# PE warm-up matmuls and the first contents of PSUM bank 7, ahead of the retention state readout for the decode samples

A Trainium2 kernel in raw Bass, reviewed for correctness before it was run.

## The reference

~~~python
import math
import jax
import jax.numpy as jnp
from jax import lax
import numpy as np
D_MODEL = 1024
BATCH = 1
SEQ = 256
DEPTH = 1
DEC_BATCH = 8
DEC_SEQ = 1
PAST_LEN = 2048
PAGE_SIZE = 128
A_GROUPS = ((128, 1), (512, 4), (2048, 16))
N_A_GROUPS = len(A_GROUPS)
A_HEADS = 8
A_HEAD_DIM = 64
A_ROT_DIM = A_HEAD_DIM // 4
A_BAND = 128
A_SCALE = A_HEAD_DIM ** -0.5
ROPE_THETA = 500000.0
R_HEADS = 4
R_QK_DIM = D_MODEL // R_HEADS
R_V_DIM = 2 * R_QK_DIM
R_CHUNK = 128
R_THETA = 10000.0
D_FF = ((8 * D_MODEL // 3 + 127) // 128) * 128
EPS = 1e-6
NEG = -1e30
A_QKV_W = N_A_GROUPS * A_HEADS * A_HEAD_DIM
R_QK_W = R_HEADS * R_QK_DIM
R_V_W = R_HEADS * R_V_DIM
SPLIT_SIZES = (A_QKV_W, A_QKV_W, A_QKV_W, R_QK_W, R_QK_W, R_V_W, R_V_W, D_MODEL, D_MODEL)
SPLIT_POINTS = tuple(sum(SPLIT_SIZES[:i + 1]) for i in range(len(SPLIT_SIZES) - 1))
D_IN = sum(SPLIT_SIZES)
kernel_name = 'hybrid_dilated_retention_macaron_step'
def _rmsnorm(x, g):
    xf = x.astype(jnp.float32)
    y = xf * lax.rsqrt(jnp.mean(xf * xf, axis=-1, keepdims=True) + EPS)
    return (y * g.astype(jnp.float32)).astype(x.dtype)
def _rms_plain(x):
    xf = x.astype(jnp.float32)
    return xf * lax.rsqrt(jnp.mean(xf * xf, axis=-1, keepdims=True) + EPS)
def _half_ffn(x, g, w_in, w_out):
    h = _rmsnorm(x, g)
    a, b = jnp.split(h @ w_in, 2, axis=-1)
    return x + (0.5 * ((jax.nn.silu(a) * b) @ w_out)).astype(x.dtype)
def _partial_rope(x, pos):
    half = A_ROT_DIM // 2
    inv = ROPE_THETA ** (-jnp.arange(half, dtype=jnp.float32) / half)
    ang = pos.astype(jnp.float32)[:, None] * inv[None, :]
    cos = jnp.cos(ang)[:, None, :]
    sin = jnp.sin(ang)[:, None, :]
    xf = x.astype(jnp.float32)
    x1 = xf[..., :half]
    x2 = xf[..., half:A_ROT_DIM]
    out = jnp.concatenate([x1 * cos - x2 * sin, x2 * cos + x1 * sin, xf[..., A_ROT_DIM:]], axis=-1)
    return out.astype(x.dtype)
def _retention_rotary(x, pos):
    half = x.shape[-1] // 2
    inv = 1.0 / (R_THETA ** jnp.linspace(0.0, 1.0, half, dtype=jnp.float32))
    ang = pos.astype(jnp.float32)[:, None] * inv[None, :]
    cos = jnp.cos(ang)[:, None, :]
    sin = jnp.sin(ang)[:, None, :]
    xf = x.astype(jnp.float32).reshape(x.shape[:-1] + (half, 2))
    xe, xo = xf[..., 0], xf[..., 1]
    out = jnp.stack([xe * cos - xo * sin, xo * cos + xe * sin], axis=-1).reshape(x.shape)
    return out.astype(x.dtype)
def _dilated_prompt(q, k, v, dil):
    B, S, H, E = q.shape
    L = S // dil
    N = B * dil
    nb = -(-L // A_BAND)
    Lp = nb * A_BAND
    def fold(t):
        return t.reshape(B, L, dil, H, E).transpose(0, 2, 1, 3, 4).reshape(N, L, H, E)
    def band(t):
        tp = jnp.pad(t, ((0, 0), (A_BAND, Lp - L), (0, 0), (0, 0))).reshape(N, nb + 1, A_BAND, H, E)
        return jnp.concatenate([tp[:, :-1], tp[:, 1:]], axis=2)
    qb = jnp.pad(fold(q), ((0, 0), (0, Lp - L), (0, 0), (0, 0))).reshape(N, nb, A_BAND, H, E)
    kb = band(fold(k))
    vb = band(fold(v))
    s = jnp.einsum('nbqhe,nbkhe->nbhqk', qb, kb, preferred_element_type=jnp.float32)
    qi = jnp.arange(A_BAND)[:, None]
    kc = jnp.arange(2 * A_BAND)[None, :]
    dist = qi - kc + A_BAND
    kpos = jnp.arange(nb)[:, None, None] * A_BAND + kc[None] - A_BAND
    mask = (dist >= 0) & (dist <= A_BAND) & (kpos >= 0)
    s = jnp.where(mask[None, :, None], s, NEG)
    lse = jax.nn.logsumexp(s, axis=-1)
    p = jnp.exp(s - lse[..., None])
    o = jnp.einsum('nbhqk,nbkhe->nbqhe', p, vb.astype(jnp.float32))
    o = o.reshape(N, Lp, H, E)[:, :L]
    lse = lse.transpose(0, 1, 3, 2).reshape(N, Lp, H)[:, :L]
    def unfold(t):
        perm = (0, 2, 1) + tuple(range(3, t.ndim + 1))
        return t.reshape((B, dil, L) + t.shape[2:]).transpose(perm).reshape((B, S) + t.shape[2:])
    return unfold(o), unfold(lse)
def _dilated_step(q, k, v, buf, window, dil):
    T = q.shape[1]
    wb = buf.shape[1]
    kv = jnp.concatenate([buf, jnp.stack([k, v], axis=2).astype(buf.dtype)], axis=1)
    nk = window // dil + 1
    cidx = wb + jnp.arange(T)[:, None] - dil * jnp.arange(nk)[None, :]
    valid = cidx >= 0
    g = kv[:, jnp.maximum(cidx, 0)]
    s = jnp.einsum('bthe,btjhe->bthj', q, g[:, :, :, 0], preferred_element_type=jnp.float32)
    s = jnp.where(valid[None, :, None, :], s, NEG)
    lse = jax.nn.logsumexp(s, axis=-1)
    p = jnp.exp(s - lse[..., None])
    o = jnp.einsum('bthj,btjhe->bthe', p, g[:, :, :, 1].astype(jnp.float32))
    return o, lse, kv[:, T:]
def _combine_groups(outs, lses):
    w = jax.nn.softmax(jnp.stack(lses, axis=0), axis=0)
    return jnp.sum(w[..., None] * jnp.stack(outs, axis=0), axis=0)
def _retention(q, k, v, s0, chunk):
    B, T, H, Dk = q.shape
    Dv = v.shape[-1]
    n = T // chunk
    log_g = jnp.log(1.0 - 2.0 ** (-5.0 - jnp.arange(H, dtype=jnp.float32)))
    i = jnp.arange(chunk, dtype=jnp.float32)
    diff = i[:, None] - i[None, :]
    causal = diff >= 0
    dmat = jnp.where(causal[None], jnp.exp(jnp.where(causal, diff, 0.0)[None] * log_g[:, None, None]), 0.0)
    q_dec = jnp.exp((i[:, None] + 1.0) * log_g[None, :])
    k_dec = jnp.exp((chunk - 1.0 - i)[:, None] * log_g[None, :])
    s_dec = jnp.exp(chunk * log_g)
    def blocks(t):
        return t.astype(jnp.float32).reshape(B, n, chunk, H, t.shape[-1]).transpose(1, 0, 2, 3, 4)
    def step(state, qkv):
        qc, kc, vc = qkv
        a = jnp.einsum('bihd,bjhd->bhij', qc, kc) * dmat[None]
        o = (jnp.einsum('bhij,bjhe->bihe', a, vc)
             + jnp.einsum('bihd,bhde->bihe', qc, state) * q_dec[None, :, :, None])
        state = state * s_dec[None, :, None, None] + jnp.einsum('bjhd,bjhe->bhde', kc * k_dec[None, :, :, None], vc)
        return state, o
    s_fin, o = lax.scan(step, s0.astype(jnp.float32), (blocks(q), blocks(k), blocks(v)))
    return o.transpose(1, 0, 2, 3, 4).reshape(B, T, H, Dv), s_fin
def _block(x, pos, attend_a, s0, p):
    (ffn1_norm, ffn1_in, ffn1_out, mix_norm, w_in, a_q_norm, a_k_norm,
     w_pa, w_pb, w_o, ffn2_norm, ffn2_in, ffn2_out) = p
    B, T, _ = x.shape
    x = _half_ffn(x, ffn1_norm, ffn1_in, ffn1_out)
    h = _rmsnorm(x, mix_norm)
    qa, ka, va, qr, kr, vr, gr, ga, gb = jnp.split(h @ w_in, SPLIT_POINTS, axis=-1)
    ha = (B, T, N_A_GROUPS * A_HEADS, A_HEAD_DIM)
    g5 = (B, T, N_A_GROUPS, A_HEADS, A_HEAD_DIM)
    qa = (_partial_rope(_rmsnorm(qa.reshape(ha), a_q_norm), pos) * A_SCALE).reshape(g5)
    ka = _partial_rope(_rmsnorm(ka.reshape(ha), a_k_norm), pos).reshape(g5)
    va = va.reshape(g5)
    oa, kv_new = attend_a(qa, ka, va)
    qr = _retention_rotary(qr.reshape(B, T, R_HEADS, R_QK_DIM), pos)
    kr = _retention_rotary(kr.reshape(B, T, R_HEADS, R_QK_DIM), pos) * (R_QK_DIM ** -0.5)
    vr = vr.reshape(B, T, R_HEADS, R_V_DIM)
    chunk = R_CHUNK if T % R_CHUNK == 0 else T
    orr, s_new = _retention(qr, kr, vr, s0, chunk)
    ob = _rms_plain(orr).reshape(B, T, R_V_W) * jax.nn.silu(gr.astype(jnp.float32))
    m = (jax.nn.sigmoid(ga.astype(jnp.float32)) * (oa.reshape(B, T, A_HEADS * A_HEAD_DIM) @ w_pa)
         + jax.nn.sigmoid(gb.astype(jnp.float32)) * (ob @ w_pb))
    x = x + (m @ w_o).astype(x.dtype)
    x = _half_ffn(x, ffn2_norm, ffn2_in, ffn2_out)
    return x, kv_new, s_new
def _attend_prompt(qa, ka, va):
    T = qa.shape[1]
    outs, lses, kv = [], [], []
    for g, (win, dil) in enumerate(A_GROUPS):
        o, l = _dilated_prompt(qa[:, :, g], ka[:, :, g], va[:, :, g], dil)
        outs.append(o)
        lses.append(l)
        keep = min(win, T)
        kv.append(jnp.stack([ka[:, T - keep:, g], va[:, T - keep:, g]], axis=2))
    return _combine_groups(outs, lses), kv
def _attend_sample(bufs):
    def attend(qa, ka, va):
        outs, lses, kv = [], [], []
        for g, (win, dil) in enumerate(A_GROUPS):
            o, l, nb = _dilated_step(qa[:, :, g], ka[:, :, g], va[:, :, g], bufs[g], win, dil)
            outs.append(o)
            lses.append(l)
            kv.append(nb)
        return _combine_groups(outs, lses), kv
    return attend
def setup_inputs(seed: int = 0) -> dict:
    key = jax.random.key(seed)
    ks = jax.random.split(key, 19)
    f32 = jnp.float32
    def nrm(k, shape, scale):
        return jax.random.normal(k, shape, f32) * scale
    def gain(k, n):
        return 1.0 + 0.05 * jax.random.normal(k, (DEPTH, n), f32)
    kv_tail = (2, A_HEADS, A_HEAD_DIM)
    return {
        'x_prompt': nrm(ks[0], (BATCH, SEQ, D_MODEL), 1.0),
        'x_sample': nrm(ks[1], (DEC_BATCH, DEC_SEQ, D_MODEL), 1.0),
        'cache_kv_a0': nrm(ks[2], (DEPTH, DEC_BATCH, min(A_GROUPS[0][0], PAST_LEN)) + kv_tail, 1.0),
        'cache_kv_a1': nrm(ks[3], (DEPTH, DEC_BATCH, min(A_GROUPS[1][0], PAST_LEN)) + kv_tail, 1.0),
        'cache_kv_a2': nrm(ks[4], (DEPTH, DEC_BATCH, min(A_GROUPS[2][0], PAST_LEN)) + kv_tail, 1.0),
        'state_ret': nrm(ks[5], (DEPTH, DEC_BATCH, R_HEADS, R_QK_DIM, R_V_DIM), 0.5),
        'ffn1_norm': gain(ks[6], D_MODEL),
        'ffn1_in': nrm(ks[7], (DEPTH, D_MODEL, 2 * D_FF), D_MODEL ** -0.5),
        'ffn1_out': nrm(ks[8], (DEPTH, D_FF, D_MODEL), D_FF ** -0.5),
        'mix_norm': gain(ks[9], D_MODEL),
        'w_in': nrm(ks[10], (DEPTH, D_MODEL, D_IN), D_MODEL ** -0.5),
        'a_q_norm': gain(ks[11], A_HEAD_DIM),
        'a_k_norm': gain(ks[12], A_HEAD_DIM),
        'w_pa': nrm(ks[13], (DEPTH, A_HEADS * A_HEAD_DIM, D_MODEL), (A_HEADS * A_HEAD_DIM) ** -0.5),
        'w_pb': nrm(ks[14], (DEPTH, R_V_W, D_MODEL), R_V_W ** -0.5),
        'w_o': nrm(ks[15], (DEPTH, D_MODEL, D_MODEL), D_MODEL ** -0.5),
        'ffn2_norm': gain(ks[16], D_MODEL),
        'ffn2_in': nrm(ks[17], (DEPTH, D_MODEL, 2 * D_FF), D_MODEL ** -0.5),
        'ffn2_out': nrm(ks[18], (DEPTH, D_FF, D_MODEL), D_FF ** -0.5),
    }
def reference(x_prompt, x_sample, cache_kv_a0, cache_kv_a1, cache_kv_a2, state_ret,
              ffn1_norm, ffn1_in, ffn1_out, mix_norm, w_in, a_q_norm, a_k_norm,
              w_pa, w_pb, w_o, ffn2_norm, ffn2_in, ffn2_out):
    yp, ys = x_prompt, x_sample
    pos_p = jnp.arange(x_prompt.shape[1], dtype=jnp.int32)
    pos_s = PAST_LEN + jnp.arange(x_sample.shape[1], dtype=jnp.int32)
    kvp0, kvp1, kvp2, rp = [], [], [], []
    kvs0, kvs1, kvs2, rs = [], [], [], []
    for l in range(DEPTH):
        p = (ffn1_norm[l], ffn1_in[l], ffn1_out[l], mix_norm[l], w_in[l], a_q_norm[l], a_k_norm[l],
             w_pa[l], w_pb[l], w_o[l], ffn2_norm[l], ffn2_in[l], ffn2_out[l])
        s0 = jnp.zeros((yp.shape[0], R_HEADS, R_QK_DIM, R_V_DIM), jnp.float32)
        yp, kv_p, r_p = _block(yp, pos_p, _attend_prompt, s0, p)
        attend_s = _attend_sample((cache_kv_a0[l], cache_kv_a1[l], cache_kv_a2[l]))
        ys, kv_s, r_s = _block(ys, pos_s, attend_s, state_ret[l], p)
        kvp0.append(kv_p[0]); kvp1.append(kv_p[1]); kvp2.append(kv_p[2]); rp.append(r_p)
        kvs0.append(kv_s[0]); kvs1.append(kv_s[1]); kvs2.append(kv_s[2]); rs.append(r_s)
    return (yp, ys,
            jnp.stack(kvp0), jnp.stack(kvp1), jnp.stack(kvp2), jnp.stack(rp),
            jnp.stack(kvs0), jnp.stack(kvs1), jnp.stack(kvs2), jnp.stack(rs))
_drawn_inputs = setup_inputs
def setup_inputs(seed=0):
    import zlib
    import numpy as np
    out = dict(_drawn_inputs(seed))
    spreads = {}
    factors = {'a_q_norm': 8.0, 'ffn2_norm': 3.014}
    for name, (base, spread) in spreads.items():
        noise = np.random.default_rng([zlib.crc32(name.encode()), seed]).standard_normal(out[name].shape)
        drawn = base * np.exp(spread * noise) if base else spread * noise
        out[name] = jnp.asarray(drawn.astype(out[name].dtype))
    for name, factor in factors.items():
        out[name] = (out[name] * factor).astype(out[name].dtype)
    return out
~~~

## The kernel before

This version read memory that it had not written, or went out of bounds:

~~~text
RuntimeError: Attempt to read data for psum tensor aux67 (id: 4) accessed memory that's partially uninitialized
~~~

Parts that the change does not touch are left out, as marked.

~~~python
from contextlib import ExitStack
import numpy as np
import concourse.bass as bass
from concourse import mybir
F32 = mybir.dt.float32
F32R = mybir.dt.float32r
ALU = mybir.AluOpType
ACT = mybir.ActivationFunctionType
AX = mybir.AxisListType
P = 128
D = 1024
KD = D // P
S = 256
B = 8
T = S + B
PAST = 2048
DFF = ((8 * D // 3 + P - 1) // P) * P
FT = DFF // P
GROUPS = ((128, 1), (512, 4), (2048, 16))
G = len(GROUPS)
AH, AE = 8, 64
AW = AH * AE
AT = G * AW // P
RH, RQ, RV = 4, 256, 512
EPS = 1e-6
NEG = -1e30
LOWEST = -3.0e38
SCALE = AE ** -0.5
PICK = 32 + B
HEADW = P + 2 * (AT - 1)
PHASES = [
# ... lines 32 to 35 left out
FO_HALVES = (6, 5, 6, 5)
RAW_RING, HI_RING = 10, 4
WARM = 10
# ... lines 39 to 45 left out
QUADS = sum(p[1] for p in PHASES)
KIND_OF = [p[0] for p in PHASES for _ in range(p[1])]
SLOTS = 4 * QUADS
# ... lines 49 to 58 left out
TABLES = {}
# ... lines 60 to 65 left out
NTAB = _at
EARLY = TABLES["ones"][1]
NGAIN = 3 * KD + 2
# ... lines 69 to 126 left out
def trunk_step(nc, xT, tables, gains, w16, w11, cache0, cache1, cache2, state_in,
               yT, kT_out, v_out, ret_out, kv0_out, kv1_out, kv2_out, state_out):
    caches, kv_outs = (cache0, cache1, cache2), (kv0_out, kv1_out, kv2_out)
    with ExitStack() as ctx:
# ... lines 131 to 164 left out
        squares = at("squares", 50688, [KD, T])
        warm = at("warm", 59136, [2, P])
        warmed = at("warmed", 60160, [1])
        xh = at("xh", 91264, [KD, T], F32R)
# ... lines 169 to 233 left out
        acc = [ctx.enter_context(nc.psum_tensor(f"acc{i}", [P, 512], F32)) for i in range(2)]
        att4 = ctx.enter_context(nc.psum_tensor("att4", [P, 4, 512], F32))
        acc += [att4[:, 0], att4[:, 1]]
        aux23, aux45 = att4[:, 0:2], att4[:, 2:4]
        aux67 = ctx.enter_context(nc.psum_tensor("aux67", [P, 2, 512], F32))
        bank4, bank5, bank6, bank7 = aux45[:, 0], aux45[:, 1], aux67[:, 0], aux67[:, 1]
        def sem(name):
            return ctx.enter_context(nc.semaphore(name))
# ... lines 242 to 300 left out
        STORES = 1 + 1 + KD + 2 * G
# ... lines 302 to 410 left out
        def pe_norm(pe, r):
            if r == 0:
                pe.wait_ge(const_in, 16)
            pe.wait_ge(sum_done, KD * (r + 1))
            nc.tensor.matmul(bank4[:, 0:T], ones, square_sum[:], start=True, stop=True).then_inc(sum_psum, 1)
        def act_x_hi(act, r, m):
            col = r * KD + m
# ... lines 418 to 507 left out
        RR = [("qr", qr), ("kr", kr)]
        NORM_AT = 2
# ... lines 510 to 548 left out
        VKIND = {"vr": (vT_ret, 2, v_ret, vs_ret, vr_turned, vr_out, vrs_out),
# ... lines 550 to 615 left out
        def pe_ret_o(pe, h):
# ... lines 617 to 619 left out
            for e in range(4):
                out = aux23[:, e // 2, (e % 2) * S:(e % 2 + 1) * S]
                cols = slice(h * RV + e * P, h * RV + (e + 1) * P)
                nc.tensor.matmul(out, v_ret[:, 0, cols], a_dec[:, 0:S], start=True, stop=False)
                last = nc.tensor.matmul(out[:, P:S], v_ret[:, 1, cols], a_dec[:, S:S + P], start=False, stop=True)
            last.then_inc(o_psum, 1)
        def act_ret_o(act, h):
# ... lines 627 to 637 left out
        def pe_ret_sum(pe, h):
            pe.wait_ge(osum_done, h + 1)
            pe.wait_ge(kdec_done, 2 * h + 2)
            nc.tensor.matmul(bank5[:, 0:S], ones, o_sum[:], start=True, stop=True).then_inc(oms_psum, 1)
        def act_ret_rms(act, h):
            act.wait_ge(oms_psum, h + 1)
# ... lines 644 to 723 left out
        def pe_qk_samples(pe):
            pe.wait_ge(qk_sq_s, 2 * AT)
            pe.wait_ge(qk_rms_done, 1)
            nc.tensor.matmul(bank5[:, 0:2 * AT * B], blocks, sq_s, start=True, stop=True).then_inc(qks_ms, 1)
        def act_qk_samples(act):
            act.wait_ge(qks_ms, 1)
# ... lines 730 to 755 left out
        def pe_qk_spread(pe, u):
# ... lines 757 to 759 left out
            for n in range(2):
                i = (2 * u + n) % AT
                last = nc.tensor.matmul(bank4[:, n * S:(n + 1) * S], sel[:, i * P:(i + 1) * P], qk_rhl[:], start=True, stop=True)
            last.then_inc(qk_spread, 1)
        def dve_qk_norm(dve, u):
# ... lines 765 to 768 left out
        STATES = B * RH
        EARLY_STATES = 8
        STATE_AT = [8 + s % 4 if s < 8 else s % 8 if s < 24 else (s - 24) % 5 for s in range(STATES)]
        STATE_SEM = [n if n < 8 else n - 4 for n in STATE_AT]
        STATE_SLOT = {2 + (s - EARLY_STATES) * 30 // 23: s for s in range(EARLY_STATES, STATES)}
# ... lines 774 to 793 left out
        def pe_state_v(pe, s):
# ... lines 795 to 798 left out
            else:
                pe.wait_ge(vr_lo, 1)
                pe.wait_ge(q_owned, 1)
            nc.tensor.matmul(bank6[:, :], picked[:, 0:1].to_broadcast([P, P]), vr_hl[:, h * RV:(h + 1) * RV], start=True, stop=True).then_inc(vb_psum, 1)
        def act_state(act, s):
            h = s % RH
# ... lines 805 to 815 left out
        def pe_state_o(pe, s):
            b, h = divmod(s, RH)
            pe.wait_ge(state_new, 2 * s + 2)
            for p in range(2):
                for e in range(4):
                    last = nc.tensor.matmul(bank7[32 * e:32 * e + B, h * P:(h + 1) * P], q_own[:, 2 * h + p, b],
                                            state_of(s)[:, p * RV + e * P:p * RV + (e + 1) * P],
                                            start=s == 0 and p == 0, stop=s == B * RH - 1 and p == 1,
                                            skip_group_check=True)
            last.then_inc(os_psum, 1)
        def act_state_rows(act):
            act.wait_ge(os_psum, B * RH)
            nc.scalar.activation(o_rows[:], bank7, ACT.Copy).then_inc(os_rows, 1)
        def pe_state_turn(pe):
            pe.wait_ge(os_rows, 1)
            for h in range(RH):
                last = nc.tensor.transpose(bank7[:, h * P:(h + 1) * P], o_rows[:, h * P:(h + 1) * P], ident)
            last.then_inc(os_turned, 1)
        def act_state_o(act):
            act.wait_ge(os_turned, 1)
            src = bank7[:].rearrange("p (h e r) -> p h e r", h=RH, e=4)[:, :, :, 0:B]
            nc.scalar.activation(o_s[:].rearrange("p (h e) b -> p h e b", e=4), src, ACT.Copy).then_inc(os_out, 1)
        def pe_samples_rows(pe, n):
# ... lines 839 to 846 left out
        def pe_scores(pe, i):
# ... lines 848 to 856 left out
            for n in range(G):
                for r in range(2):
# ... lines 859 to 861 left out
                    last = nc.tensor.matmul(att4[:, 2 * r + n // 2, c - keys:c], qk[rows, t, qb * P:(qb + 1) * P],
                                            qk[rows, AT + t, 0:keys], start=True, stop=True)
            last.then_inc(att_scores, 1)
        def att_view(t, qb):
# ... lines 866 to 945 left out
        KEYS = (0, 1, 2, 3, 4, 7)
# ... lines 947 to 954 left out
        VALUES = ((0, 1, 2, 3), (8, 9, 4, 7), (5, 6, 10, 11))
# ... lines 956 to 1002 left out
        def pe_score_clear(pe):
            pe.wait_ge(os_out, 1)
            some = qk[:, 0:2].rearrange("p t x -> p (t x)")[:, 0:NK]
            for n in range(4):
                nc.tensor.matmul(bank7[32 * n:32 * n + 32, 0:NK], head[:, 32:64], some, start=True, stop=False,
                                 skip_group_check=True)
        def pe_key_score(pe, i):
            b, g = i // G, i % G
# ... lines 1011 to 1013 left out
            for n in range(4):
                last = nc.tensor.matmul(bank7[32 * n:32 * n + 16, g * P:(g + 1) * P], q_blk[:, 4 * g + n, 16 * b:16 * b + 16],
                                        keyT[i % 3][:, n * P:(n + 1) * P], start=False, stop=False, skip_group_check=True)
            last.then_inc(key_scored, 1)
        def pe_own_score(pe):
            for g in range(G):
                for n in range(4):
                    last = nc.tensor.matmul(bank7[32 * n:32 * n + 16, G * P + g:G * P + g + 1], own_blk[:, 4 * g + n],
                                            ones[:, 0:1], start=False, stop=g == G - 1, skip_group_check=True)
            last.then_inc(dec_pe, 1)
        NK = G * P + G
        def dve_dec_max(dve):
            dve.wait_ge(dec_pe, 1)
            nc.vector.tensor_reduce(dec_m[:, 0:1], bank7[:, 0:NK], AX.X, ALU.max).then_inc(dec_dve, 1)
            dve.wait_ge(dec_dve, 1)
            nc.vector.tensor_scalar(dec_m[:, 1:2], dec_m[:, 0:1], -SCALE, None, ALU.mult).then_inc(dec_dve, 1)
        def act_dec_exp(act):
            act.wait_ge(dec_dve, 2)
            nc.scalar.activation(dec_p[:], bank7[:, 0:NK], ACT.Exp, bias=dec_m[:, 1:2], scale=SCALE,
                                 accum_out=dec_m[:, 2:3]).then_inc(dec_act, 1)
        def dve_dec_prob(dve):
# ... lines 1035 to 1042 left out
        def pe_dec_turn(pe):
# ... lines 1044 to 1047 left out
            nc.tensor.matmul(att4[0:B, 0, 0:G * P], const("rsel"), dec_diag[:].rearrange("p g r -> p (g r)"),
                             start=True, stop=True).then_inc(dec_pe, 1)
        def act_dec_turn(act):
            act.wait_ge(dec_pe, 2)
# ... lines 1052 to 1057 left out
        def pe_dec_own(pe):
# ... lines 1059 to 1061 left out
            for g in range(G):
                for n in range(4):
                    nc.tensor.matmul(bank7[:, 256 + n * 16:256 + (n + 1) * 16],
                                     v_s[0:B, g * AW + n * P:g * AW + (n + 1) * P], dec_own[0:B, g, 32 * n:32 * n + 16],
                                     start=g == 0 and n == 0, stop=False, skip_group_check=True)
        def pe_dec_v(pe, group):
            half, g = group // G, group % G
# ... lines 1069 to 1082 left out
        def pe_dec_gather(pe):
            for half in range(2):
                for n in range(4):
                    out = bank7[:, 256 + n * 16 + 8 * half:256 + n * 16 + 8 * half + 8]
                    last = nc.tensor.matmul(out, v_own[half][:, n * P:(n + 1) * P], const("own_seq"),
                                            start=False, stop=half == 1 and n == 3, skip_group_check=True)
            last.then_inc(dec_pe, 1)
        def dve_dec_out(dve):
            dve.wait_ge(dec_pe, 3)
            for r in range(2):
                rows = slice(r * AE, (r + 1) * AE)
                nc.vector.tensor_copy(oa[rows, :, S:T].rearrange("p n (c b) -> p n c b", c=2),
                                      bank7[rows, 256:320].rearrange("p (n c r b) -> p n c r b", n=4, c=2, r=2)[:, :, :, r]
                                      ).then_inc(dec_dve, 1)
        DEC_DVE = 4 + G + 2
        fi1, fo1, p_qr, p_kr, p_vr, p_gr, p_qk, p_v, p_gb, p_pb, p_ga, p_pa, p_wo, fi2, fo2 = phases
        SPREAD_AT = {18 + u: u for u in range(AT // 2)}
        SPREAD_AT.update({28 + u: AT // 2 + u for u in range(AT // 2)})
        V_TURNED = {t: t - 4 for t in range(4, AT)}
        V_LAST = 4
        DEC_V = {2: (7,), 3: (4, 4), 4: (5,), 5: (5, 5)}
        ATT_AT = 5
        ATT = AH
        OA_SPLIT = {0: (0,), 1: (1,), 3: (2,), 6: (3,)}
        block = ctx.enter_context(nc.Block())
        @block.sync
        def _(sp):
# ... lines 1110 to 1121 left out
            ROWS = 256
# ... lines 1123 to 1218 left out
        def _(act):
            load(act, 0)
            act.wait_ge(cleared, 1)
            nc.scalar.activation(warmed[:], warm[:, 0, 0:1], ACT.Sqrt)
            act.wait_ge(gain_in, 16)
            for m in range(KD):
# ... lines 1225 to 1432 left out
                        dve_rinv(dve, 1)
                        dve_turn_scale(dve)
                    if 0 <= slot - NORM_AT < KD:
                        dve_normed(dve, slot - NORM_AT)
                    if 1 <= slot - NORM_AT <= KD and (slot - NORM_AT) % 2:
                        normed_low(dve, nc.vector, slot - NORM_AT - 1)
                    dve_ahead(dve, ph.q0 + t // 4, t % 4)
                    if t % 2:
                        turn_head(dve, nc.vector, ph, t // 2, which)
            for t in range(16):
                if t:
                    dve_v_tile(dve, p_vr, t - 1)
                dve_ahead(dve, p_vr.q0 + t // 4, t % 4)
            dve_v_tile(dve, p_vr, 15)
            dve.wait_ge(vr_hi, 1)
            nc.vector.tensor_tensor(vr_hl[32:PICK], vs_ret[0:B], vr_hl[0:B].bitcast(F32), ALU.subtract).then_inc(vr_lo, 1)
            for h in range(RH):
                for j in range(4):
                    if j == 0:
                        dve_ret_a(dve, h)
                    if j == 2:
                        dve_ret_sum(dve, h)
                    if j % 2:
                        dve_state(dve, 2 * h + j // 2)
                    dve_gr_tile(dve, p_gr, 4 * h + j)
                    dve_ahead(dve, p_gr.q0 + h, j)
                    if j == 0 and h:
                        for part in range(3):
                            dve_ret_norm(dve, p_gr, h - 1, part)
            def qk_slot(s, q, j):
                if s in STATE_SLOT:
                    dve_state(dve, STATE_SLOT[s])
                if 2 <= s < 2 * AT + 2:
                    dve_qk_swap(dve, p_qk, s - 2)
                if s in (AT + 3, 2 * AT + 2):
                    dve_qk_rinv(dve, s // (2 * AT))
                if s == 2 * AT + 3:
                    dve_qk_samples_rinv(dve)
                if s == 2 * AT + 4:
                    dve_qk_samples(dve)
                if s in SPREAD_AT:
                    dve_qk_norm(dve, SPREAD_AT[s])
                t = s - 2 * AT
                if t in V_TURNED:
                    if V_TURNED[t] == 0:
                        for n in range(5, 8):
                            dve.wait_ge(state_stored[n], 16 * STATE_SEM.count(n))
                    dve_v_tile(dve, p_v, V_TURNED[t])
                dve_ahead(dve, q, j)
                if s in (AT + 4, 2 * AT + 3):
                    dve_qk_rlo(dve, s // (2 * AT))
            dve.wait_ge(state_stored[5], 32)
            for t in range(2 * AT):
                qk_slot(t, p_qk.q0 + t // 4, t % 4)
                if 1 <= t < 4:
                    dve_ret_norm(dve, p_gr, RH - 1, t - 1)
            for t in range(AT):
                qk_slot(2 * AT + t, p_v.q0 + t // 4, t % 4)
                if t == AT - 1:
                    dve.wait_ge(small_act, 1)
                    nc.vector.tensor_reduce(os_sum[:], o_s2[:].rearrange("p (h e) b -> p h b e", e=4), AX.X,
                                            ALU.add).then_inc(small_step, 1)
            for t in range(KD):
                if t < V_LAST:
                    dve_v_tile(dve, p_v, AT - V_LAST + t)
                for i in range(3 * t, 3 * t + 3):
                    if i % 2:
                        key_copy(dve, i)
                if t == 1:
                    dve.wait_ge(small_act, 2)
                    nc.vector.reciprocal(os_sum[:], os_sum[:]).then_inc(small_step, 1)
                    dve.wait_ge(small_step, 2)
                    nc.vector.tensor_tensor(o_s[:].rearrange("p (h e) b -> p h e b", e=4),
                                            o_s[:].rearrange("p (h e) b -> p h e b", e=4),
                                            os_sum[:].unsqueeze(2).to_broadcast([P, RH, 4, B]),
                                            ALU.mult).then_inc(small_step, 1)
                    dve.wait_ge(small_step, 3)
                    nc.vector.tensor_tensor(ob[:, :, S:T], ob[:, :, S:T], o_s[:], ALU.mult).then_inc(small_step, 1)
                dve_ahead(dve, p_gb.q0 + t // 4, t % 4)
            def pb_tile(m):
                dve.wait_ge(pe_half, 4 * p_pb.q0 + 2 * m + 2)
                nc.vector.tensor_tensor(gate_b[:, m], gate_b[:, m], acc[bank_of(p_pb, m)][:, 0:T],
                                        ALU.mult).then_inc(out_of["dve"], 1)
            def att(u):
                i, second = divmod(u - ATT_AT, 2)
                if u < ATT_AT:
                    return
                if second:
                    if i < ATT:
                        dve_sum_inverse(dve, i, 1)
                        turned_copy(dve, i, 0, 1)
                else:
                    if 1 <= i <= ATT:
                        turned_copy(dve, i - 1, 1, 1)
                    if i < ATT:
                        dve_scores(dve, i, 0)
                        dve_scores(dve, i, 1)
            for i in range(16):
                if i == 0:
                    dve_dec_max(dve)
                if i == 1:
                    dve.wait_ge(out_of["act"], p_gb.out0 + KD)
                    dve_dec_prob(dve)
                if i == ATT_AT:
                    dve_dec_own_rows(dve, 0)
                    dve_dec_own_rows(dve, 1)
                if i == ATT_AT + 2:
                    dve_dec_out(dve)
                att(i)
                if i % 2:
                    pb_tile(i // 2)
                dve_ahead(dve, p_pb.q0 + i // 4, i % 4)
            for t in range(KD):
                att(16 + t)
                dve_ahead(dve, p_ga.q0 + t // 4, t % 4)
                for n in OA_SPLIT.get(t, ()):
                    dve.wait_ge(oa_hi, n + 1)
                    nc.vector.tensor_tensor(oal[:, n], oa[:, n], oah[:, n].bitcast(F32),
                                            ALU.subtract).then_inc(oa_split, 1)
            for j in range(4):
                for m in (2 * j, 2 * j + 1):
                    dve.wait_ge(pe_half, 4 * p_pa.q0 + j + 1)
                    dve.wait_ge(gate_done, m + 1)
                    nc.vector.tensor_tensor(merge_a[:, m % 2], gate_a[:, m], acc[bank_of(p_pa, m)][:, 0:T],
                                            ALU.mult).then_inc(out_of["dve"], 1)
                    dve.wait_ge(out_of["dve"], p_pa.out0 + m + 1)
                    if m >= 2:
                        dve.wait_ge(merge_lo[m % 2], m // 2)
                    nc.vector.tensor_tensor(merge[:, m % 2], merge_a[:, m % 2], gate_b[:, m],
                                            ALU.add).then_inc(merge_done, 1)
                dve.wait_ge(merge_hi, 2 * j + 2)
                nc.vector.tensor_tensor(hl[:, 2 * j + 1], merge[:, 1], hh[:, 2 * j + 1].bitcast(F32),
                                        ALU.subtract).then_inc(merge_lo[1], 1)
                dve_ahead(dve, p_pa.q0, j)
            for m in range(KD):
                dve.wait_ge(pe_half, 4 * p_wo.q0 + m + 1)
                dve_add_x(dve, p_wo, m, 1.0, bank_of(p_wo, m))
                dve_ahead(dve, p_wo.q0 + m // 4, m % 4)
                dve_x_lo(dve, 2, m)
                dve_sum_square(dve, 2, m)
            dve_rinv(dve, 2)
            ffn(fi2, fo2, None)
        @block.gpsimd
        def _(pool):
            def ffn(fi):
                for qq in range(fi.quads):
                    pool_fi_quad(pool, fi, qq)
            nc.gpsimd.memset(warm[:], 0.0).then_inc(cleared, 1)
            ffn(fi1)
            pool.wait_ge(out_of["dve"], fo1.out0 + KD)
            nc.gpsimd.memset(vr_hl[:].bitcast(F32), 0.0).then_inc(cleared, 1)
            pool.wait_ge(tab_in, 16)
            for which, ph in enumerate((p_qr, p_kr)):
                for h in range(RH):
                    turn_head(pool, nc.gpsimd, ph, h, which)
                    if which == 0:
                        normed_low(pool, nc.gpsimd, 2 * h + 1)
            pool.wait_ge(rr_done, RH)
            pool.wait_ge(rr_pool, 3 * RH)
            nc.gpsimd.tensor_tensor(q_own[:], qr[:, :, S:T].unsqueeze(2).to_broadcast([P, 2 * RH, B, B]),
                                    const("seq").rearrange("p (b c) -> p b c", b=B).unsqueeze(1).to_broadcast(
                                        [P, 2 * RH, B, B]), ALU.mult).then_inc(q_owned, 1)
            pool.wait_ge(os_psum, 6)
            for n in (4, 5):
                pool.wait_ge(state_stored[n], 32)
            nc.gpsimd.memset(qk_rhl[:].bitcast(F32), 0.0).then_inc(cleared, 1)
            for t in range(2 * AT):
                pool_qk_rot(pool, p_qk, t)
            pool_blocks(pool)
            def split_ob(h):
                pool.wait_ge(ob_hi, h + 1)
                nc.gpsimd.tensor_tensor(obl[:, 4 * h:4 * h + 4], ob[:, 4 * h:4 * h + 4],
                                        obh[:, 4 * h:4 * h + 4].bitcast(F32), ALU.subtract).then_inc(ob_split, 1)
            for h in range(RH):
                split_ob(h)
            for m in range(0, KD, 2):
                pool.wait_ge(merge_hi, m + 1)
                nc.gpsimd.tensor_tensor(hl[:, m], merge[:, m % 2], hh[:, m].bitcast(F32),
                                        ALU.subtract).then_inc(merge_lo[0], 1)
            ffn(fi2)
        @block.tensor
        def _(pe):
            def ffn(fi, fo, r, norm_at):
                for qq in range(fi.quads):
                    for j in range(4):
                        pe_wide_half(pe, fi, qq, j, normed_tile(pe, r) if qq == 0 and j == 0 else None,
                                     {7: [lambda: pe_norm(pe, r)]} if 4 * qq + j == norm_at else None)
                for m in range(fo.quads):
                    pe_fo_quad(pe, fo, m, m % 2)
            pe.wait_ge(cleared, 1)
            for _ in range(WARM):
                nc.tensor.matmul(bank7[:, 0:2 * P], warm[:, 0], warm[:].rearrange("p n e -> p (n e)"), start=True, stop=True)
            ffn(fi1, fo1, 0, 2)
            for ph in (p_qr, p_kr):
                for qq in range(ph.quads):
                    for j in range(4):
                        first = ph is p_qr and qq == 0 and j == 0
                        pe_wide_half(pe, ph, qq, j, normed_tile(pe, 1) if first else None,
                                     {7: [lambda: pe_norm(pe, 1)]} if first else None)
            pe.wait_ge(tab_in, 16)
            for t in range(16):
                pe_wide_half(pe, p_vr, t // 4, t % 4, normed_tile(pe, None) if t == 0 else None, between={7: [lambda: pe_v_tile(pe, p_vr, t - 1)]} if t else None)
            pe.wait_ge(rr_done, 2 * RH)
            pe.wait_ge(rr_pool, 6 * RH)
            def ret_a(h):
                if h == 0:
                    pe.wait_ge(vr_out, 16)
                    pe.wait_ge(vrs_out, 16)
                pe_ret_a(pe, h)
            for h in range(RH):
                pe_wide_half(pe, p_gr, h, 0, between={2: [] if h else [lambda: pe_v_tile(pe, p_vr, 15)],
                                                      6: ([lambda: pe_state_o(pe, 2 * h - 1)] if h else []) + [lambda: ret_a(h)]})
                pe_wide_half(pe, p_gr, h, 1, between={0: [lambda: pe_state_v(pe, 2 * h)], 4: [lambda: pe_ret_o(pe, h)]})
                pe_wide_half(pe, p_gr, h, 2, between={7: [lambda: pe_state_o(pe, 2 * h), lambda: pe_ret_state(pe, h)]})
                pe_wide_half(pe, p_gr, h, 3, between={0: [lambda: pe_state_v(pe, 2 * h + 1)], 6: [lambda: pe_ret_sum(pe, h)]})
            def slot_steps(s):
                steps = {k: [] for k in range(KD)}
                if s in STATE_SLOT:
                    steps[0].append(lambda: pe_state_v(pe, STATE_SLOT[s]))
                if s == 2:
                    steps[1].append(lambda: pe_state_o(pe, EARLY_STATES - 1))
                if s - 1 in STATE_SLOT:
                    steps[1].append(lambda: pe_state_o(pe, STATE_SLOT[s - 1]))
                if 2 <= s < 2 * AT + 2:
                    steps[6 if s == AT + 2 else 1].append(lambda: pe_qk_ms(pe, s - 2))
                if s == 2 * AT + 1:
                    steps[5].append(lambda: pe_qk_samples(pe))
                if s in SPREAD_AT:
                    steps[2].append(lambda: pe_qk_spread(pe, SPREAD_AT[s]))
                return steps
            def bank_waits():
                pe.wait_ge(orms_done, RH)
                pe.wait_ge(adec_done, 2 * RH)
                pe.wait_ge(snew_out, 2 * RH)
            def qk_quad(qq):
                for j in range(4):
                    steps = slot_steps(4 * qq + j)
                    if 4 * qq + j == 1:
                        steps[0].insert(0, bank_waits)
                    pe_wide_half(pe, p_qk, qq, j, between=steps)
            for qq in range(p_qk.quads):
                qk_quad(qq)
            def v_tile(i):
                if i == 0:
                    pe.wait_ge(qk_rms_done, 2)
                    pe.wait_ge(qks_rms, 1)
                pe_v_tile(pe, p_v, i)
            def small_sum():
                pe.wait_ge(small_step, 1)
                pe.wait_ge(qk_done, AT)
                nc.tensor.matmul(bank4[:, 0:RH * B], ones, os_sum[:].rearrange("p h b -> p (h b)"), start=True,
                                 stop=True).then_inc(small_pe, 1)
            for t in range(AT):
                steps = slot_steps(RH * p_qk.quads + t)
                if t in V_TURNED:
                    steps[1].append(lambda: v_tile(V_TURNED[t]))
                if t == AT - 1:
                    steps[1].append(lambda: pe_state_turn(pe))
                pe_wide_half(pe, p_v, t // 4, t % 4, between=steps)
            for t in range(KD):
                steps = {k: [] for k in range(KD)}
                if t < V_LAST:
                    steps[3].append(lambda: pe_v_tile(pe, p_v, AT - V_LAST + t))
                for n in range(3):
                    steps[3].append(lambda n=n: pe_key_turn(pe, 3 * t + n))
                if t == 0:
                    steps[3] += [small_sum, lambda: pe_score_clear(pe)]
                else:
                    for n in range(3):
                        steps[3].append(lambda n=n: pe_key_score(pe, 3 * t - 3 + n))
                pe_wide_half(pe, p_gb, t // 4, t % 4, between=steps)
            pe.wait_ge(ob_split, RH)
            def att_steps(u):
                steps = {k: [] for k in range(KD)}
                i, second = divmod(u - ATT_AT, 2)
                if u == 0:
                    steps[1] += [lambda n=n: pe_key_score(pe, n) for n in range(B * G - 3, B * G)] + [lambda: pe_own_score(pe)]
                if u == 2:
                    steps[0].append(lambda: pe_dec_turn(pe))
                for n, k in enumerate(DEC_V.get(u, ())):
                    steps[k].append(lambda n=n: pe_dec_v(pe, sum(len(DEC_V[w]) for w in DEC_V if w < u) + n))
                if u == ATT_AT + 1:
                    steps[7] += [lambda: pe_dec_own(pe), lambda: pe_dec_gather(pe)]
                if u < ATT_AT:
                    return steps
                if second:
                    if 1 <= i <= ATT:
                        steps[3].append(lambda: pe_pv(pe, i - 1))
                    if i < ATT:
                        steps[3 if i else 7].append(lambda: pe_turn(pe, i, 0))
                else:
                    if 1 <= i <= ATT:
                        steps[2].append(lambda: pe_turn(pe, i - 1, 1))
                    if i < ATT:
                        steps[2].append(lambda: pe_scores(pe, i))
                return steps
            for i in range(16):
                m = i // 2
                pe_wait_half(pe, p_pb.q0 + i // 4, i % 4)
                if i % 2 == 0:
                    pe_wait_acc(pe, p_pb, m, 2)
                steps = att_steps(i)
                for t in range(8):
                    for step in steps[t]:
                        step()
                    k = 8 * (i % 2) + t
                    last = three_passes(acc[bank_of(p_pb, m)][:, 0:T], 4 * p_pb.q0 + i, t, obh[:, k], obl[:, k], k == 0, k == 15)
                last.then_inc(pe_half, 1)
            for t in range(KD):
                pe_wide_half(pe, p_ga, t // 4, t % 4, between=att_steps(16 + t))
            for j in range(4):
                pe_wait_half(pe, p_pa.q0, j)
                for m in (2 * j, 2 * j + 1):
                    pe_wait_acc(pe, p_pa, m, 4)
                    for k in range(4):
                        if m == 0:
                            pe.wait_ge(oa_split, k + 1)
                        last = three_passes(acc[bank_of(p_pa, m)][:, 0:T], 4 * p_pa.q0 + j, 4 * (m % 2) + k, oah[:, k], oal[:, k],
                                            k == 0, k == 3)
                last.then_inc(pe_half, 1)
            def k_rows(n):
                pe.wait_ge(att_out, ATT)
                pe_samples_rows(pe, n)
            LATE = 3
            for m in range(LATE):
                pe_wait_half(pe, p_wo.q0, m)
                pe_wait_acc(pe, p_wo, m, 4)
                for k in range(6):
                    if m == 0:
                        pe.wait_ge(merge_lo[k % 2], k // 2 + 1)
                    three_passes(acc[bank_of(p_wo, m)][:, 0:T], 4 * p_wo.q0 + m, k, hh[:, k], hl[:, k], k == 0, False)
            for m in range(LATE):
                for k in range(6, KD):
                    if m == 0:
                        pe.wait_ge(merge_lo[k % 2], k // 2 + 1)
                    last = three_passes(acc[bank_of(p_wo, m)][:, 0:T], 4 * p_wo.q0 + m, k, hh[:, k], hl[:, k], False,
                                        k == KD - 1)
                last.then_inc(pe_half, 1)
            for m in range(LATE, KD):
                pe_wide_half(pe, p_wo, m // 4, m % 4, None, {4: [lambda: k_rows(m - 4)]} if 4 <= m < 7 else None)
            ffn(fi2, fo2, 2, 0)
def tiles_of(w, order):
    return [w[k * P:(k + 1) * P, cols] for k, cols in order]
def unit_array(w, orders):
    return np.stack([np.concatenate(tiles_of(w, order), axis=1) for order in orders])
def weight_units(i):
    def cols(a, step=1):
        return slice(a, a + P * step, step)
    def wide(w, starts, kt=KD):
        return unit_array(w, [[(k, c) for c in starts[n:n + 2] for k in range(kt)] for n in range(0, len(starts), 2)])
    def ffn_in(w):
        return wide(w, [cols(o + t * P) for t in range(FT) for o in (0, DFF)])
    def ffn_out(w):
        return unit_array(w, [[(k, cols(m * P)) for k in range(h * 11, h * 11 + 11)] for m in range(KD) for h in range(2)])
    w = i["w_in"][0]
    at = np.cumsum([0, G * AW, G * AW, G * AW, RH * RQ, RH * RQ, RH * RV, RH * RV, D, D])
    qa, ka, va, qr, kr, vr, gr, ga, gb = (int(a) for a in at[:9])
    def run(start, n):
        return [cols(start + t * P) for t in range(n)]
    def halves(start):
        return [cols(start + h * RQ + p, 2) for h in range(RH) for p in range(2)]
    pb = unit_array(i["w_pb"][0], [[(k, cols(m * P)) for k in range(16)] for m in range(KD)])
    pa = unit_array(i["w_pa"][0], [[(k, cols(m * P)) for m in range(n, n + 4) for k in range(4)] for n in (0, 4)])
    w16 = np.concatenate([
        ffn_in(i["ffn1_in"][0]), wide(w, halves(qr)), wide(w, halves(kr)), wide(w, run(vr, 16)), wide(w, run(gr, 16)),
        wide(w, run(qa, AT) + run(ka, AT)), wide(w, run(va, AT)), wide(w, run(gb, KD)), pb, wide(w, run(ga, KD)), pa,
        wide(i["w_o"][0], run(0, KD)), ffn_in(i["ffn2_in"][0])])
    w11 = np.concatenate([ffn_out(i["ffn1_out"][0]), ffn_out(i["ffn2_out"][0])])
    return w16, w11
def kernel(**inputs):
    import concourse.bacc as bacc
    from concourse.bass_utils import run_bass_kernel_spmd
    i = {k: np.asarray(v) for k, v in inputs.items()}
    tokens = np.concatenate([i["x_prompt"][0], i["x_sample"][:, 0]])
    xT = np.ascontiguousarray(tokens.T.reshape(KD, P, T).transpose(1, 0, 2))
    norms = [i[n][0].reshape(KD, P).T for n in ("ffn1_norm", "mix_norm", "ffn2_norm")]
    heads = [np.tile(i[n][0], 2)[:, None] for n in ("a_q_norm", "a_k_norm")]
    w16, w11 = weight_units(i)
    caches = [i[f"cache_kv_a{g}"][0].reshape(B, -1, 2 * AW) for g in range(G)]
    arrays = {"xT": xT, "tables": build_tables(), "gains": np.ascontiguousarray(np.concatenate(norms + heads, axis=1)),
              "w16": w16, "w11": w11, "cache0": caches[0], "cache1": caches[1], "cache2": caches[2],
              "state_in": i["state_ret"][0]}
# ... lines 1815 to 1818 left out
    args = [nc.dram_tensor(n, a.shape, mybir.dt.from_np(a.dtype), kind="ExternalInput").ap() for n, a in arrays.items()]
    args += [nc.dram_tensor(n, s, F32, kind="ExternalOutput").ap() for n, s in outs.items()]
# ... lines 1821 to 1832 left out
~~~

## The change

Ten matmuls on a zeroed SBUF tile keep the tensor engine busy at kernel start, and their results land in `bank7`. The change alternates the destination between the two 256-column halves, so the same ten instructions also leave the whole bank holding zeros. The sample-state readout later writes only 8 rows of each 32-row quadrant of that bank. The scalar engine then copies all 128 rows out for a transpose, so the rows between must already hold finite data.

~~~diff
--- before.py
+++ after.py
@@ -1619,10 +1619,10 @@
                                      {7: [lambda: pe_norm(pe, r)]} if 4 * qq + j == norm_at else None)
                 for m in range(fo.quads):
                     pe_fo_quad(pe, fo, m, m % 2)
             pe.wait_ge(cleared, 1)
-            for _ in range(WARM):
-                nc.tensor.matmul(bank7[:, 0:2 * P], warm[:, 0], warm[:].rearrange("p n e -> p (n e)"), start=True, stop=True)
+            for n in range(WARM):
+                nc.tensor.matmul(bank7[:, n % 2 * S:(n % 2 + 1) * S], warm[:, 0], warm[:].rearrange("p n e -> p (n e)"), start=True, stop=True)
             ffn(fi1, fo1, 0, 2)
             for ph in (p_qr, p_kr):
                 for qq in range(ph.quads):
                     for j in range(4):
~~~

## The check

The check is the build for the chip, then a run in the instruction-level simulator with its race detector on. The run must end, and the outputs must be finite and agree with the reference within bounds. The ways it can end:

A. it passes
B. a data race: two accesses to the same memory (SBUF, PSUM or DRAM) that nothing orders, a PSUM bank conflict among them
C. a semaphore race: a wait that different increments can meet, or an increment or clear that is not ordered with a wait and can change what the wait sees
D. deadlock or hang: instructions wait on each other for ever, whether the build finds the cycle, the simulator stops, or the run times out
E. NaN or inf turns up in an output or on the way
F. wrong values: finite, but they differ from the reference by more than the check allows
G. a read of memory that was never written or still holds another tile's data, or an access out of bounds
H. the build refuses the kernel: no space, an operand or instruction that the hardware rules do not allow, or a check of the builder such as low-precision accumulation
I. the chip stops the program with an error

## The review, before the run

**Which read failed.** The tensor is `aux67`, that is `bank6` and `bank7`.
- `pe_state_v` fills `bank6[:, :]` in one matmul, 128 rows by 512 columns, so reads of its result are covered.
- `pe_state_o` writes `bank7[32 * e:32 * e + B, h * P:(h + 1) * P]`. That is rows 0–7, 32–39, 64–71 and 96–103, over all 512 columns.
- `act_state_rows` reads all of `bank7`. Before the change the warm-up filled only columns 0–255, so 24 rows per quadrant in columns 256–511 were never written. This fits "partially uninitialized".

**Coverage after the change.** `n % 2 * S` gives 0 or 256, so the slices are 0:256 and 256:512. The moving operand is `[P, 2*P]`, width 256. The stationary operand `warm[:, 0]` is 128 by 128, so 128 rows are written. With `WARM = 10` each half is written five times, with 0·0 = 0. Every word of the bank is defined.

**Written-bits.** Each odd trip's `start=True` clears the bits of columns 0–255, and `pe_state_o` with `s == 0 and p == 0` clears them again per quadrant. The Trainium skill's PSUM page says `first_mm` clears bits and leaves data, so the zeros survive. The simulator could have refused words whose bit is clear. However, `pe_ret_o` starts two regions of one `aux23` bank in turn, and `pe_qk_spread` does the same in `bank4`. Retention readout comes before the state rows, so that pattern was evidently accepted.

**Accumulation in `pe_state_o`.** The start falls at s=0, p=0 for e=0..3, once per quadrant. Later h find clear bits and overwrite; later b add. `q_own` is zero except where c equals b, so row 32e+c collects sample c. The page's quadrant-wide bit setting does no harm, because the gap rows are never matmul targets in this group.

**Order.** `pe.wait_ge(cleared, 1)` puts the warm-up after the memset of `warm`. Warm-up and state matmuls share the PE queue, and the skill's TensorE page says matmuls complete in program order. The reader waits `act.wait_ge(os_psum, B * RH)`, 32. Increments are 7 in `p_gr` (s=0..6), one at slot 2 (s=7) and 24 through `STATE_SLOT`, in total 32. Slots run from 2 to 32, so the last `pe_state_o` is at slot 33 and `pe_state_turn` follows at slot 35. No visible step uses `bank7` between warm-up and s=0.

**Downstream of the old stop.**
- The transposes wait `os_rows` and write `bank7[j, 128h + 32e + c]`. `act_state_o` reads it as `(h e r)` with `0:B`, which matches.
- `pe_score_clear` waits `os_out` and clears all four quadrants over `NK = 387` columns before `pe_key_score` adds with `start=False`. `dve_dec_max` reads exactly those 387 columns.
- `pe_dec_own` starts once and covers 256:320 on 128 rows, the range that `dve_dec_out` reads.

**Build and Python scope.** Shapes, dtypes and instruction count are unchanged. Each output is 1 KiB inside one bank, and each group is closed by `stop=True`. The name `n` is already local to the PE function, and the lambdas that use it bind it by default argument.

**Numerics.** Gap rows become zeros in `o_rows` and then unused columns after the transpose.

**Least trusted.** The decode tail after `act_state_rows` deserves the least trust: the hidden waits of `pe_key_turn`, `key_copy` and `pe_dec_v`. The key path is tight: `keyT[i % 3]` has three buffers, and turns 3–5 stand on the PE before score 0. This works only if turn 5 does not need copy 3 to have drained its PSUM slot. The failing run stopped before that part, so that run did not validate it; nothing visible contradicts it.

Chances: A 66%, B 8%, C 3%, D 5%, E 2%, F 7%, G 7%, H 1%, I 1%.

Forecast: A

## The result

The version passed the check.

## Why

**The changed lines.** `aux67` holds `bank6` and `bank7`. The first visible read that covers more of `bank7` than was written is in `act_state_rows`: `nc.scalar.activation(o_rows[:], bank7, ACT.Copy)`, all 128 rows by 512 columns. Its main writer, `pe_state_o`, fills only `bank7[32 * e:32 * e + B, ...]`, that is 8 rows in each quadrant of 32. The other 24 rows must come from the warm-up.

The old warm-up wrote `bank7[:, 0:2 * P]` ten times, so columns 256–511 of those rows stayed unwritten. The new slices are 0:256 on even n and 256:512 on odd n. Trips 0 and 1 together define every word as 0·0. The tool text names only `aux67`, but the two versions differ in nothing else, and the later one passed. That places the gap in the upper half of `bank7`; that `act_state_rows` was the read is inferred from the printed lines.

**Data under cleared bits.** Each `start=True` clears written-bits beyond its own columns. Trip 9 writes the upper half, and `pe_state_o` clears again in each quadrant at s=0, p=0. The zeros must outlive that. The Trainium skill's PSUM page says that `first_mm` clears bits and leaves data, and the pass shows that the simulator accepts the read. For h>0 the first write has `start=False`. It overwrites where the bit is clear and would add onto zero where it is set, so the value is the same either way.

**Order.** `pe.wait_ge(cleared, 1)` holds the warm-up until `warm` is zeroed; without it the operands could be unwritten SBUF. Warm-up and `pe_state_o` are in one PE queue. The reader waits `act.wait_ge(os_psum, B * RH)`, 32:
- the `p_gr` loop runs s=0..6, 7 increments;
- slot 2 runs s=7, 1 increment;
- `STATE_SLOT` has 24 entries, each read out one slot later, in slots 3 to 33.

The transpose stands at slot 35. By itself, a lower wait would not cover the last writes of the PE to the bank.

**Re-use of the bank.** `pe_state_turn` overwrites `bank7` after `pe.wait_ge(os_rows, 1)`. `pe_score_clear` overwrites it after `pe.wait_ge(os_out, 1)`. Each wait holds the PE's write until ScalarE's read is complete. `act_state_o` takes only `[:, :, :, 0:B]`, so the padding reaches no output. It still had to be written and finite, since the copy reads it.

**After the old stop.** `pe_score_clear` covers `0:NK`, 387 columns on all four quadrants, and `dve_dec_max` reads exactly that range. `pe_dec_own` has one `start` for four column blocks in 256:320, where scores stood before. That relies on the clear reaching past the 16 columns of the first matmul. The right outputs fit that, as far as the printed lines go.

**Not settled.** The waits inside `pe_key_turn`, `key_copy` and `pe_dec_v` are not printed. The pass shows only that this part ended, drew no race report and gave accepted values. A variant with a smaller `WARM`, or with another user of `bank7` before s=0, was not run.

## On a chip

Nothing shown ran on a chip. The skill's PSUM page supports the change there, since `first_mm` clears bits and not data on trn2; by the same page PSUM keeps old contents between kernels, so a chip might have read stale words in the earlier version without reporting anything. The real timing of the warm-up, and of the engines around `bank7`, is left open.

## The review in hindsight

The forecast was right. The deciding step was to set the rows and columns that `pe_state_o` writes against the full-bank read in `act_state_rows`, and then to compute the new slices: "`n % 2 * S` gives 0 or 256, so the slices are 0:256 and 256:512". That tied the message on `aux67` to one read and showed the read closed.

The review also raised a way in which full coverage could still have failed, a read of words whose written-bit a later `start=True` had cleared. It answered with the skill page and with `pe_ret_o` and `pe_qk_spread` as precedents. The precedents are indirect, because the code that reads those banks is not printed, but the conclusion held.

The count of `os_psum` to 32 was done with real trips and matches the code. The key ring was named as least trusted and left open. That was fair, since its waits are not printed, and the pass contradicts nothing in that passage. No real flaw stands out.

## What to carry to other kernels

When an instruction reads a whole PSUM bank, set the rows and columns of every earlier writer against that read; row groups padded to 32 leave gaps that some other write must fill. If an unrelated instruction supplies the filler, such as a warm-up matmul, its slices become part of the kernel's correctness and have to be counted like any other write. On trn2 a `start=True` in the same bank clears written-bits but not data, so zeros laid down earlier remain readable wherever no later matmul writes.
